# A change to a kernel

A Trainium2 kernel in Tile. Each change is traced through the code before it is run; then its result is given, and at the end why.

## The inputs

From the reference program:

~~~python
D_MODEL = 2048
BATCH = 1
SEQ = 256
DEPTH = 1
EPS = 1e-6
GLA_HEADS = 8
GLA_DV = D_MODEL // 2 // GLA_HEADS
GLA_DK = GLA_DV // 2
GLA_GATE_RANK = 16
GLA_GATE_NORMALIZER = 16.0
GLA_CHUNK = 64
MOBA_HEADS = 8
MOBA_HEAD_DIM = D_MODEL // 2 // MOBA_HEADS
MOBA_BLOCK = 256
MOBA_TOPK = 3
MOBA_QCHUNK = 32
ROPE_THETA = 500000.0
ROPE_DIMS = MOBA_HEAD_DIM // 4
PEER_HEADS = 8
PEER_N_KEYS = 128
PEER_N_EXPERTS = PEER_N_KEYS * PEER_N_KEYS
PEER_QUERY_DIM = 256
PEER_TOPK = 16
PEER_TOKEN_CHUNK = 128
IN_SPLITS = (GLA_HEADS * GLA_DK, GLA_HEADS * GLA_DK, GLA_HEADS * GLA_DV, GLA_HEADS * GLA_DV, GLA_GATE_RANK,
             MOBA_HEADS * MOBA_HEAD_DIM, MOBA_HEADS * MOBA_HEAD_DIM, MOBA_HEADS * MOBA_HEAD_DIM)
IN_WIDTH = sum(IN_SPLITS)
MIX_WIDTH = GLA_HEADS * GLA_DV + MOBA_HEADS * MOBA_HEAD_DIM
kernel_name = "hybrid_gla_moba_peer_adaln"
_drawn_inputs = setup_inputs
def setup_inputs(seed: int = 0) -> dict:
    key = jax.random.key(seed)
    ks = jax.random.split(key, 16)
    D = D_MODEL
    nrm = lambda k, shape, s: jax.random.normal(k, shape, jnp.float32) * s
    return {
        "x": nrm(ks[0], (BATCH, SEQ, D), 1.0),
        "c": nrm(ks[1], (BATCH, D), 1.0),
        "positions": jnp.broadcast_to(jnp.arange(SEQ, dtype=jnp.int32)[None, :], (BATCH, SEQ)),
        "w_ada": nrm(ks[2], (D, 6 * D), 0.5 * D ** -0.5),
        "b_ada": nrm(ks[3], (6 * D,), 0.01),
        "norm1_g": 1.0 + nrm(ks[4], (D,), 0.02),
        "w_in": nrm(ks[5], (D, IN_WIDTH), D ** -0.5),
        "gla_w_a2": nrm(ks[6], (GLA_GATE_RANK, GLA_HEADS * GLA_DK), GLA_GATE_RANK ** -0.5),
        "gla_b_a": nrm(ks[7], (GLA_HEADS * GLA_DK,), 0.1),
        "gla_norm_g": 1.0 + nrm(ks[8], (GLA_DV,), 0.02),
        "moba_q_norm_g": 1.0 + nrm(ks[9], (MOBA_HEAD_DIM,), 0.02),
        "moba_k_norm_g": 1.0 + nrm(ks[10], (MOBA_HEAD_DIM,), 0.02),
        "w_out": nrm(ks[11], (MIX_WIDTH, D), MIX_WIDTH ** -0.5),
        "norm2_g": 1.0 + nrm(ks[12], (D,), 0.02),
        "peer_w_q": nrm(ks[13], (D, PEER_HEADS * PEER_QUERY_DIM), D ** -0.5),
        "peer_sub_keys": nrm(ks[14], (PEER_HEADS, 2, PEER_N_KEYS, PEER_QUERY_DIM // 2), (PEER_QUERY_DIM // 2) ** -0.5),
        "peer_u": nrm(jax.random.fold_in(ks[15], 0), (PEER_N_EXPERTS, D), D ** -0.5),
        "peer_v": nrm(jax.random.fold_in(ks[15], 1), (PEER_N_EXPERTS, D), 1.0),
    }
def setup_inputs(seed=0):
    import zlib
    import numpy as np
    out = dict(_drawn_inputs(seed))
    spreads = {}
    factors = {'norm1_g': 3.979,
     'gla_b_a': 3.576,
     'gla_norm_g': 16.518,
     'moba_q_norm_g': 23.573,
     'moba_k_norm_g': 8.0,
     'norm2_g': 8.0}
    for name, (base, spread) in spreads.items():
        noise = np.random.default_rng([zlib.crc32(name.encode()), seed]).standard_normal(out[name].shape)
        drawn = base * np.exp(spread * noise) if base else spread * noise
        out[name] = __import__('jax').numpy.asarray(drawn.astype(out[name].dtype))
    for name, factor in factors.items():
        out[name] = (out[name] * factor).astype(out[name].dtype)
    return out
~~~

## The kernel

This version passes the check below. Parts that the changes do not touch are left out, as marked.

~~~python
import math
from contextlib import ExitStack
import numpy as np
import concourse.bass as bass
import concourse.tile as tile
from concourse import mybir
from concourse._compat import with_exitstack
F32 = mybir.dt.float32
F32R = mybir.dt.float32r
F16 = mybir.dt.float16
I32 = mybir.dt.int32
U32 = mybir.dt.uint32
AF = mybir.ActivationFunctionType
OP = mybir.AluOpType
AX = mybir.AxisListType
PSUM = bass.MemoryType.PSUM
D = 2048
T = 256
KB = D // 128
EPS = 1e-6
NJ = 128
LOPOOL = True
ADA_AT = (15, 18, 21, 24, 27, 30, 48, 51, 54, 57, 60, 80, 83, 86, 89, 92)
AHEAD = 16
EARLY = 4
ATLAST = 1
ROOM = 8
IDLE = 1
START = 2
SPLITS = 3
LOADS = 7
EARLYX = 4
WFIRST = 5
WMORE = 2
ON_V = (121,)
ANGLES = 12
SMALL = 2
FIRSTS = (8, 21, 42, 55)
ROPES = (65, 66, 69, 73)
ATTENDS = (76, 79, 79, 83, 85, 86)
GLA = 90
SILU = 98
GATE = 104
RESID = 111
LEAD = -30
SLOPE = 20
MORE = 42
GATE_SCALE = 4096.0
NEG = -3.0e38
MASKED = -1.0e30
def _pieces(value, bits, n):
    out, rest = [], value
    for _ in range(n - 1):
        e = math.floor(math.log2(abs(rest)))
        step = 2.0 ** (e - bits + 1)
        p = math.trunc(rest / step) * step
        out.append(p)
        rest -= p
    out.append(float(np.float32(rest)))
    return out
@with_exitstack
def hybrid_layer(ctx, tc, x, c, c_row, pos, w_ada, w_gate, b_cols, n1g, w_in, w_ga, wa2, ba, gla_g, q_g, k_g,
                 w_out, n2g, w_q, keys, u, v, out, dbg=None):
    nc = tc.nc
    V, S, G, P = nc.vector, nc.scalar, nc.gpsimd, nc.tensor
    consts = ctx.enter_context(tc.tile_pool(name="consts", bufs=1))
    hTp = ctx.enter_context(tc.tile_pool(name="hTp", bufs=4))
    dram = ctx.enter_context(tc.tile_pool(name="dram", bufs=1, space=bass.MemoryType.DRAM))
    ctx.enter_context(tc.manual_schedule(engines={mybir.EngineType.SP}))
    def dump(name, ap):
        if dbg and name in dbg:
            nc.sync.dma_start(out=dbg[name], in_=ap)
    def const(shape, dtype, name):
        return consts.tile(shape, dtype, name=name)
    ccol = const([128, KB], F32, "ccol")
    jp = const([128, 128], F32, "jp")
    G.iota(jp, pattern=[[1, 128]], base=0, channel_multiplier=-1, allow_small_or_imprecise_dtypes=True)
    ident = const([128, 128], F32, "ident")
    V.tensor_scalar(ident, jp, 0.0, None, op0=OP.is_equal)
    ones = const([128, 128], F32, "ones")
    V.memset(ones, 1.0)
    io128 = const([128, 128], F16, "io128")
    G.iota(io128, pattern=[[1, 128]], base=0, channel_multiplier=0, allow_small_or_imprecise_dtypes=True)
    io16 = const([128, 16], F32, "io16")
    G.iota(io16, pattern=[[1, 16]], base=0, channel_multiplier=0, allow_small_or_imprecise_dtypes=True)
    nhalf = const([128, 16], F32, "nhalf")
    V.memset(nhalf, -0.5)
# ... lines 88 to 92 left out
    def load(src, pool, width=2048):
        raw = pool.tile([128, width], F32, name="raw")
        if len(src.shape) == 3:
            nc.sync.dma_start(out=raw.rearrange("p (b n) -> p b n", b=src.shape[1]), in_=src)
        else:
            nc.sync.dma_start(out=raw, in_=src)
        return raw
    def rstd_of(pool, ss, n, width, tag):
        r = pool.tile([128, n], F32, name=tag, tag=tag)
        G.tensor_scalar(r, ss, 1.0 / width, EPS, op0=OP.mult, op1=OP.add)
        G.tensor_tensor(r, r, nhalf[:, :n], op=OP.pow)
        return r
    clock = {"PE": 0.0}
    def pe(out, lhs, rhs, **kw):
        clock["PE"] += rhs.free_size() / 1000 * (0.422 if rhs.dtype == F32R else 0.836)
        P.matmul(out, lhs, rhs, **kw)
    def mm3(ps, lh, ll, rh, rl, start, stop):
        pe(ps, lh, rh, start=start, stop=False)
        pe(ps, lh, rl, start=False, stop=False)
        pe(ps, ll, rh, start=False, stop=stop)
    sc = const([128, KB], F32, "sc")
    def ada_step(ch, b, acc, raw):
        for k in range(2):
            kb = 2 * b + k
            w = raw[:, 512 * k:512 * (k + 1)]
            if kb == 0:
                V.tensor_scalar(acc, w, sc[:, 0:1], None, op0=OP.mult)
            else:
                V.scalar_tensor_tensor(acc, w, sc[:, kb:kb + 1], acc, op0=OP.mult, op1=OP.add)
    def ada_end(ch, acc, ps):
        with tc.high_priority():
            for k in range(4):
                pe(ps[:, k:k + 1], acc[:, 128 * k:128 * (k + 1)], ones[:, 0:1], start=True, stop=True)
            V.tensor_tensor(mod[:, 4 * ch:4 * ch + 4], ps[:, 0:4], bcol[:, 4 * ch:4 * ch + 4], op=OP.add)
    def split_hi(r, pool=None, tag="hl"):
        t = (pool or hlp).tile([128, 2, 1024], F32R, name="hl", tag=tag)
        S.activation(t[:, 0], r, AF.Copy)
        return t
    def split_lo(r, t, eng):
        eng.tensor_tensor(t[:, 1], r, t[:, 0].bitcast(F32), op=OP.subtract)
        return t
    def split(r, eng):
        return split_lo(r, split_hi(r), eng)
    def shifted(k0, n, zT, which):
        full = w4([128, n, T], "full")
        for k in range(n):
            V.tensor_scalar(full[:, k], zT[:, k], acol[:, which, k0 + k:k0 + k + 1],
                            mod[:, 48 * which + k0 + k:48 * which + k0 + k + 1], op0=OP.mult, op1=OP.add)
        return full
    def hi_of(full, t=None, k0=0, n=4):
        if t is None:
            t = hTp.tile([128, 2, 4, T], F32R, name="hT")
        S.activation(t[:, 0, k0:k0 + n], full, AF.Copy)
        return t
    def lo_of(full, t, k0=0, n=4):
        V.tensor_tensor(t[:, 1, k0:k0 + n], full, t[:, 0, k0:k0 + n].bitcast(F32), op=OP.subtract)
        return t
    def a_cols(which, k0, n=4):
        V.scalar_tensor_tensor(acol[:, which, k0:k0 + n], mod[:, 48 * which + 16 + k0:48 * which + 16 + k0 + n],
                               1.0, ncol[:, which, k0:k0 + n], op0=OP.add, op1=OP.mult)
    front = ExitStack()
    pj = ctx.enter_context(tc.tile_pool(name="pj", bufs=1))
    rawp = ctx.enter_context(tc.tile_pool(name="rawp", bufs=6))
    hlp = ctx.enter_context(tc.tile_pool(name="hl1", bufs=4))
    adap = front.enter_context(tc.tile_pool(name="adap", bufs=3))
    c1 = front.enter_context(tc.tile_pool(name="c1", bufs=1))
    wk = front.enter_context(tc.tile_pool(name="wk", bufs=2))
    psA = front.enter_context(tc.tile_pool(name="psA", bufs=2, space=PSUM))
    def w4(shape, name, dtype=F32):
        return wk.tile(shape, dtype, name=name, tag="w4", bufs=3)
    def w2(shape, name, dtype=F32):
        return wk.tile(shape, dtype, name=name, tag="w2", bufs=3)
    def mm_ps(name="mm"):
        return psA.tile([128, 512], F32, name=name, tag="mm", bufs=4)
    def tp_ps(name="tp"):
        return psA.tile([128, 512], F32, name=name, tag="tp", bufs=2)
    def at_ps(name="at"):
        return psA.tile([128, 512], F32, name=name, tag="at", bufs=2)
    def big(name, slot):
        return pj.tile([128, 2048], F32, name=name, tag=f"pj{slot}")
    EN = mybir.EngineType
    ordered = ExitStack()
    ordered.enter_context(tc.manual_schedule(engines={EN.PE, EN.DVE, EN.Activation, EN.Pool}))
    def pair_of(name):
        t = hTp.tile([128, 2, 2048], F32, name=name, tag="x2", bufs=1)
        return [t[:, 0], t[:, 1]]
    scb = c1.tile([128, 2048], F32, name="scb")
    modp = c1.tile([128, 2, 80], F32, name="modp")
    crow = big("crow", 5)[0:1]
    nc.sync.dma_start(out=crow, in_=c_row)
    chunks = [0, 4, 1, 5, 2, 6, 3, 7, 8, 9, 10, 11, 12, 16, 13, 17, 14, 18, 15, 19]
    groups = [(0, 2), (16, 2), (2, 2), (18, 2)] + [(4 * ch, 4) for ch in chunks[2:]]
    columns = [(m + i, hf) for m, n in groups for i in range(n) for hf in range(2)]
    ends = {(m + n - 1, 1): slice(m, m + n) for m, n in groups}
    coming, ada = [], {"loaded": 0, "done": 0}
    def ada_load():
        if ada["loaded"] < len(columns):
            m, hf = columns[ada["loaded"]]
            coming.append((load(w_ada[m, hf], adap, 1024), m, hf))
            ada["loaded"] += 1
    def ada_op():
        if not coming:
            return
        raw, m, hf = coming.pop(0)
        V.scalar_tensor_tensor(raw, raw, 1.0, scb[:, 1024 * hf:1024 * (hf + 1)], op0=OP.mult, op1=OP.mult,
                               accum_out=modp[:, hf, m:m + 1])
        ada["done"] += 1
        ms = ends.get((m, hf))
        if ms:
            V.tensor_tensor(mod[:, ms], modp[:, 0, ms], modp[:, 1, ms], op=OP.add)
            V.tensor_tensor(mod[:, ms], mod[:, ms], bcol[:, ms], op=OP.add)
        ada_load()
    def ada_until(n):
        while ada["done"] < n:
            ada_op()
    sums = [(n, [(0, hf)]) for hf in range(2) for n in range(12)] + [(n, [(1, 0), (1, 1)]) for n in range(12)]
    sums += [(n, [(q, 0), (q, 1)]) for q in (2, 3) for n in range(6)] + [(n, [(2, 0), (2, 1), (3, 0), (3, 1)]) for n in range(6, 12)]
    items = [("in", q, n, hf, group) for n, group in sums for q, hf in group]
    items += [("out", 0, n, i) for n in range(4) for i in range(4)]
    items += [None] * IDLE
    items += [("out", 1, n, i) for n in range(4) for i in range(4)]
    weights_in = [it for it in items if it]
    raws, parts = [], []
    def w_load():
        if len(raws) < len(weights_in):
            kind, q, n, i = weights_in[len(raws)][:4]
            raws.append(load(w_in[n, q, i] if kind == "in" else w_out[q, n, i // 2, i % 2], rawp, 1024))
    def w_split(eng=G):
        if len(parts) < len(weights_in):
            parts.append(split(raws[len(parts)], eng))
    xs = pair_of("x")
    nc.sync.dma_start(out=xs[0], in_=x[0:128])
    ada_load()
# ... lines 226 to 228 left out
    for n in range(4):
        ps = mm_ps("cb")
        P.matmul(ps, ones[0:1], crow[:, 512 * n:512 * (n + 1)], start=True, stop=True)
        S.activation(scb[:, 512 * n:512 * (n + 1)], ps, AF.Silu)
    nc.sync.dma_start(out=bcol, in_=b_cols)
    nc.sync.dma_start(out=ncol[:, 0], in_=n1g)
    cmask = c1.tile([128, 128], F32, name="cmask")
    V.tensor_scalar(cmask, jp, 0.0, MASKED, op0=OP.is_gt, op1=OP.mult)
    low = c1.tile([128, 128], F32, name="low")
    V.tensor_scalar(low, jp, 0.0, 0.0625, op0=OP.is_ge, op1=OP.mult)
    V.memset(low[0:64, 64:128], 0.0)
    upp = c1.tile([128, 128], F32, name="upp")
    V.tensor_scalar(upp, jp, 0.0, 0.0625, op0=OP.is_lt, op1=OP.mult)
    V.memset(upp[64:128, 0:64], 0.0)
    allow = c1.tile([128, 128], U32, name="allow")
    V.tensor_scalar(allow, low, 0.0, None, op0=OP.is_gt)
    chunk_of = c1.tile([128, 2], F32, name="chunk_of")
# ... lines 246 to 248 left out
    ss = [wk.tile([128, 2], F32, name="ssh") for _ in range(2)]
    for i in range(START):
        ada_op()
    for tt in range(2):
        for hf in range(2):
            S.activation(w4([128, 1024], "sq"), xs[tt][:, 1024 * hf:1024 * (hf + 1)], AF.Square, accum_out=ss[tt][:, hf:hf + 1])
    rs = []
    for tt in range(2):
        V.tensor_tensor(ss[tt][:, 0:1], ss[tt][:, 0:1], ss[tt][:, 1:2], op=OP.add)
        for _ in range(2 - 2 * tt):
# ... lines 259 to 262 left out
    zTt = [hTp.tile([128, 2048], F32, name=name, tag="hT") for name in ("zTa", "zTb")]
    def turn_x(p2s):
        for p2 in p2s:
            ps = tp_ps()
            for k in range(2):
                for tt in range(2):
                    kb = 2 * p2 + k
                    P.transpose(ps[:, 256 * k + 128 * tt:256 * k + 128 * (tt + 1)], xs[tt][:, 128 * kb:128 * (kb + 1)], ident)
            S.activation(zTt[p2 // 4][:, 512 * (p2 % 4):512 * (p2 % 4 + 1)], ps, AF.Copy)
            yield
    for _ in turn_x(range(EARLYX)):
# ... lines 274 to 278 left out
    h1 = [None] * 4
    def first_h(q, k0=0, n=4):
        ada_until(16 * q + 4 * (k0 + n))
        a_cols(0, 4 * q + k0, n)
        zT4 = zTt[q // 2][:, 1024 * (q % 2):1024 * (q % 2 + 1)].rearrange("p (k t) -> p k t", k=4)
        full = shifted(4 * q + k0, n, zT4[:, k0:k0 + n], 0)
        yield
        h1[q] = hi_of(full, h1[q], k0, n)
        yield
        lo_of(full, h1[q], k0, n)
    def run(gen):
        for _ in gen:
            pass
    for _ in range(WMORE):
# ... lines 293 to 296 left out
    wa2t = c1.tile([32, 512], F32, name="wa2t")
    glag = c1.tile([128, 128], F32, name="glag")
    qkg = c1.tile([128, 2, 32], F32, name="qkg")
    qkcol = c1.tile([128, 2], F32, name="qkcol")
# ... lines 301 to 305 left out
    gahl = c1.tile([128, 2, KB * 16], F32R, name="gahl")
    ga = c1.tile([128, 2, 16], F32, name="ga")
    def small_loads():
        D_ = nc.sync
# ... lines 310 to 329 left out
    cs = c1.tile([128, 2, 2, 16], F32, name="cs")
    tabs = c1.tile([128, 2, 2, 4, 16], F32, name="tabs")
    freq = c1.tile([128, 16], F32, name="freq")
# ... lines 333 to 335 left out
    posf = c1.tile([128, 2], F32, name="posf")
    ang = c1.tile([128, 2, 2, 16], F32, name="ang")
    kk = c1.tile([128, 2, 2, 16], F32, name="kk")
    magic = 1.5 * 2.0 ** 23
    def reduce_by(a, k, period, bits, n):
        V.tensor_scalar(k, a, 1.0 / period, magic, op0=OP.mult, op1=OP.add)
        V.tensor_scalar(k, k, magic, None, op0=OP.subtract)
        for p in _pieces(period, bits, n):
            V.scalar_tensor_tensor(a, k, -p, a, op0=OP.mult, op1=OP.add)
# ... lines 345 to 364 left out
    held = {}
    def project(q, n, hf, group, part):
        first, last = (q, hf) == group[0], (q, hf) == group[-1]
        if first:
# ... lines 369 to 402 left out
    mixm = [hTp.tile([128, 2, 4, T], F32R, name="mixm", tag="hT") for _ in range(2)]
    scale = 128.0 ** -0.5
    def rope(tt, i):
# ... lines 406 to 410 left out
        ss8 = wk.tile([128, 8], F32, name="ss8")
# ... lines 412 to 434 left out
    def attend(tt, h0):
        nk, nh = tt + 1, 4 // (tt + 1)
# ... lines 437 to 447 left out
        mx = wk.tile([128, nh], F32, name="mx")
        V.tensor_reduce(mx, sm, AX.X, OP.max, negate=True)
        yield
        den = wk.tile([128, nh], F32, name="den")
# ... lines 452 to 475 left out
    gaT = c1.tile([32, T], F32, name="gaT")
    V.memset(gaT, 1.0)
    mixg = []
    def gate_silu():
        for tt in range(2):
            g2 = gg[:, 1024 * tt:1024 * (tt + 1)]
            S.activation(g2, g2, AF.Silu)
        yield
        for tt in range(2):
            g3 = gg[:, 1024 * tt:1024 * (tt + 1)].rearrange("p (h d) -> p h d", h=8)
            V.tensor_tensor(g3, g3, glag[:, None, :].to_broadcast([128, 8, 128]), op=OP.mult)
            yield
    def gla():
# ... lines 489 to 544 left out
        decs = wk.tile([128, 2, 8], F32, name="dec")
# ... lines 546 to 552 left out
        before = [states[0][:, 0], states[0][:, 1], states[1][:, 0], states[1][:, 1]]
        V.memset(before[0], 0.0)
        pas = []
        def scores(tt, par):
            pa = at_ps("pa")
            qdT, kdT = gTT[:, 1024 * tt:1024 * tt + 512], gTT[:, 1024 * tt + 512:1024 * (tt + 1)]
            rows = slice(64 * par, 64 * par + 64)
            for h in range(4):
                cols = slice(128 * h, 128 * (h + 1))
                pe(pa[:, cols], kdT[rows, cols], qdT[rows, cols], start=True, stop=True)
            return pa
        def masked(tt, par, pa):
            am = quarter(tt, par)
            V.memset(am, 0.0)
            V.copy_predicated(am.rearrange("p (h l) -> p h l", h=4), allow[:, None, :].to_broadcast([128, 4, 128]),
                              pa.rearrange("p (h l) -> p h l", h=4))
        def update(cc):
            tt, trow = cc // 2, slice(64 * (cc % 2), 64 * (cc % 2 + 1))
            pup = tp_ps("pup")
            for hh in range(8):
                rows = slice(64 * (hh % 2), 64 * (hh % 2) + 64)
                pe(pup[rows, 128 * (hh // 2):128 * (hh // 2 + 1)], quarter(tt, 3)[trow, 64 * hh:64 * (hh + 1)],
                         gv[trow, 1024 * tt + 128 * hh:1024 * tt + 128 * (hh + 1)], start=True, stop=True)
            return pup
        def updated(cc, pup):
            for hp in range(4):
                hs, dc = slice(128 * hp, 128 * (hp + 1)), 2 * hp + cc % 2
                V.scalar_tensor_tensor(before[cc + 1][:, hs], before[cc][:, hs], decs[:, cc // 2, dc:dc + 1], pup[:, hs],
                                       op0=OP.mult, op1=OP.add)
        def read(tt):
            qdT = gTT[:, 1024 * tt:1024 * tt + 512]
            po_ = [at_ps("po0"), at_ps("po1")]
            for hh in range(8):
                par, slot = hh % 2, hh // 2
                rows, ocol = slice(64 * par, 64 * par + 64), slice(128 * slot, 128 * (slot + 1))
                for cc in range(2):
                    pe(po_[par][64 * cc:64 * (cc + 1), ocol], qdT[rows, 128 * slot + 64 * cc:128 * slot + 64 * (cc + 1)],
                             before[2 * tt + cc][rows, ocol], start=True, stop=False)
                pe(po_[par][:, ocol], quarter(tt, par)[:, 128 * slot:128 * (slot + 1)],
                         gv[:, 1024 * tt + 128 * hh:1024 * tt + 128 * (hh + 1)], start=False, stop=True)
            return po_
        def taken(tt, po_):
            oo = w4([128, 8, 128], "oo")
            sq = ges[tt][:, 0:1024].rearrange("p (h d) -> p h d", h=8)
            for par in range(2):
                o3 = po_[par].rearrange("p (h d) -> p h d", h=4)
                S.activation(oo.rearrange("p (h b) d -> p b h d", b=2)[:, par], o3, AF.Copy)
                S.activation(sq.rearrange("p (h b) d -> p b h d", b=2)[:, par], o3, AF.Square)
            return oo, sq
        def normed(tt, oo, sq):
            ss8 = wk.tile([128, 8], F32, name="ss8")
# ... lines 604 to 633 left out
        mixg.extend(hTp.tile([128, 2, 4, T], F32R, name="mixg", tag="hT") for _ in range(2))
        t0 = taken(0, po0)
# ... lines 636 to 638 left out
        masked(1, 1, pas[1])
        n0 = normed(0, *t0)
        next(n0)
        yield
        po1 = read(1)
        next(n0)
        yield
        t1 = taken(1, po1)
        next(n0)
        yield
        n1 = normed(1, *t1)
        next(n1)
        run(n0)
        yield
        next(n1)
        yield
        next(n1)
        yield
        run(n1)
    ssx = c1.tile([128, 2, 4], F32, name="ssx")
    x2 = pair_of("x2")
    gate1 = []
    def gate_one():
        ada_until(96)
        gate1.append(big("gate1", 3))
        for q in range(4):
            dg = w2([128, 512], "dg")
            for k in range(4):
                V.tensor_scalar(dg[:, 128 * k:128 * (k + 1)], ident, mod[:, 32 + 4 * q + k:33 + 4 * q + k], None, op0=OP.mult)
            yield
            ps = tp_ps("g1")
            pe(ps, ones, dg, start=True, stop=True)
            S.activation(gate1[0][:, 512 * q:512 * (q + 1)], ps, AF.Copy)
    def out_project(half, n, i, part):
# ... lines 673 to 685 left out
        def after():
            for tt in range(2):
                t = x2[tt][:, ns]
                if half == 0:
                    S.activation(t, pss[tt], AF.Copy)
                else:
                    g = w2([128, 512], "gated")
                    V.tensor_tensor(g, pss[tt], gate1[0][:, ns], op=OP.mult)
                    V.tensor_tensor(t, t, g, op=OP.add)
                    S.activation(g, t, AF.Square, accum_out=ssx[:, tt, n:n + 1])
            if half == 1:
                active.append(turned(n))
        return after
    def residual():
        for n in range(4):
            ns = slice(512 * n, 512 * (n + 1))
            xr = [w2([128, 512], "xr") for _ in range(2)]
            for tt in range(2):
                S.dma_start(out=xr[tt], in_=x[128 * tt:128 * (tt + 1), ns])
            yield
            for tt in range(2):
                t = x2[tt][:, ns]
                V.tensor_tensor(t, t, gate1[0][:, ns], op=OP.mult)
                V.tensor_tensor(t, t, xr[tt], op=OP.add)
    z2 = []
    def turned(n):
        if n % 2 == 0:
            z2.append(big("z2", n).rearrange("p (k t) -> p k t", k=8))
        yield
        yield
        for k2 in range(2):
            ps = tp_ps()
            for k in range(2):
                for tt in range(2):
                    kb = 4 * n + 2 * k2 + k
                    P.transpose(ps[:, 256 * k + 128 * tt:256 * k + 128 * (tt + 1)], x2[tt][:, 128 * kb:128 * (kb + 1)], ident)
            k0 = 4 * (n % 2) + 2 * k2
            S.activation(z2[n // 2][:, k0:k0 + 2], ps.rearrange("p (k t) -> p k t", k=2), AF.Copy)
    begins = [(SMALL, small_loads()), (ANGLES, angle_steps()), (1, turn_x(range(EARLYX, 8))), (GLA, gla()), (SILU, gate_silu()), (GATE, gate_one()),
              (RESID, residual())]
# ... lines 726 to 728 left out
    active, after, at = [], None, 0
    while len(parts) < SPLITS:
        w_split()
    for step, it in enumerate(items):
        if it:
            while len(raws) < min(len(weights_in), at + LOADS):
                w_load()
            w_split(V if step in ON_V else G)
            nxt = (project if it[0] == "in" else out_project)(*it[1:], parts[at])
            at += 1
        else:
            nxt = None
        while coming and 1.456 * (len(raws) + ada["loaded"]) + LEAD < clock["PE"] + (SLOPE * step + MORE * max(0, step - 58)) / 100:
            ada_op()
        if after:
            after()
        after = nxt
        active += [g for at_, g in begins if at_ == step]
        active = [g for g in active if next(g, g) is not g]
    if after:
        after()
    for g in active:
        run(g)
    if dbg:
        for i, m in enumerate(mixg + mixm):
            dump(f"mix{i}", m.bitcast(F32))
    ktile = big("keys", 4)
    S.dma_start(out=ktile, in_=keys)
    selt = big("sel", 5)
    rs = []
    for tt in range(2):
        ss1 = wk.tile([128, 1], F32, name="ss")
        V.tensor_reduce(ss1, ssx[:, tt], AX.X, OP.add)
        rs.append(rstd_of(wk, ss1, 1, D, "rs"))
    ada_op()
# ... lines 764 to 766 left out
    rows = at_ps("rows")
    pe(rows[:, 0:T], ones, dg, start=True, stop=True)
    h2 = []
    for q in range(4):
# ... lines 771 to 773 left out
        t = hTp.tile([128, 2, 4, T], F32R, name="hT")
# ... lines 775 to 786 left out
    if dbg:
        for tt in range(2):
            dump(f"x2_{tt}", x2[tt])
        for q in range(4):
            dump(f"h2_{q}", h2[q].bitcast(F32))
# ... lines 792 to 795 left out
    def q_head(h, mid=None):
        qt = adap.tile([128, 2, T], F32, name="qt", tag="raw")
        order = [(cc, hf) for hf in range(2) for cc in range(2)] if h == 0 else [(cc, hf) for cc in range(2) for hf in range(2)]
        parts, pq = {}, {}
        for cc, hf in order:
            if h == 0 or hf == 0:
                for f in ((hf,) if h == 0 else range(2)):
                    parts[cc, f] = split(load(w_q[2 * h + cc, f], rawp, 1024), (G, V)[cc * f])
            if hf == 0:
                pq[cc] = mm_ps("pq")
        runs = [(cc, 4 * i) for i in range(4) for cc in range(2)] if h == 0 else [(cc, 4 * i) for cc in range(2) for i in range(4)]
        for cc, k0 in runs:
            for kb in range(k0, k0 + 4):
                pt_ = parts[cc, kb // 8]
                cs_ = slice(128 * (kb % 8), 128 * (kb % 8 + 1))
                hq = h2[kb // 4]
                mm3(pq[cc][:, 0:T], pt_[:, 0, cs_], pt_[:, 1, cs_], hq[:, 0, kb % 4], hq[:, 1, kb % 4], kb == 0, kb == KB - 1)
            if mid and (cc, k0) == (0, 4):
                mid()
            if k0 == 12:
                S.activation(qt[:, cc], pq[cc][:, 0:T], AF.Copy)
        return qt
    def top_k(h, qt, pair):
        ipos, indf = pair
        for tt in range(2):
            ps = at_ps("sps")
            for cc in range(2):
                P.matmul(ps[:, 128 * cc:128 * (cc + 1)], qt[:, cc, 128 * tt:128 * (tt + 1)],
                         ktile[:, 128 * (2 * h + cc):128 * (2 * h + cc + 1)], start=True, stop=True)
            tk = w4([128, 3, 256], "tk")
            sv = tk[:, 0].rearrange("p (c k) -> p c k", c=2)
# ... lines 827 to 831 left out
            val = wk.tile([128, 2, 16], F32, name="val")
            ind = wk.tile([128, 2, 16], U32, name="ind")
# ... lines 834 to 850 left out
    def pick(h, pair):
# ... lines 852 to 857 left out
        V.tensor_copy(ab[:, 0:2], rc)
        row, col, t0, t1 = (ab[:, i] for i in range(4))
        V.scalar_tensor_tensor(t0, row, 9.0, col, op0=OP.is_ge, op1=OP.mult)
        V.tensor_scalar(t1, row, 1.0, 8.0, op0=OP.is_equal, op1=OP.mult)
        V.tensor_tensor(row, row, t0, op=OP.add)
        V.tensor_tensor(col, col, t0, op=OP.subtract)
        V.tensor_scalar(row, row, 1.0, 0.0, op0=OP.subtract, op1=OP.max)
        V.tensor_tensor(col, col, t1, op=OP.add)
        eqs = []
        for tt in range(2):
            for cc in range(2):
                eq = w2([128, 2, 16, 16], "eq")
                V.tensor_tensor(eq, ab[:, cc, 32 * tt:32 * (tt + 1)].rearrange("p (h k) -> p h k", h=2)[:, :, :, None].to_broadcast([128, 2, 16, 16]),
                                io16[:, None, None, :].to_broadcast([128, 2, 16, 16]), op=OP.is_equal)
                G.tensor_tensor(eq, eq, indf[:, tt, cc, :, None, :].to_broadcast([128, 2, 16, 16]), op=OP.mult)
                eqs.append((eq, sel[:, tt, cc, 16 * h:16 * (h + 2)].rearrange("p (h k) -> p h k", h=2)))
        return eqs
    def picked(eqs):
        for eq, o in eqs:
            V.tensor_reduce(o, eq, AX.X, OP.add)
    gels = [big(f"gel{i}", i).rearrange("p (j t) -> p j t", j=8) for i in range(2)]
    def gel_of(j):
        return gels[j % AHEAD // 8][:, j % 8]
    def u_half(j, hf):
        return split(load(u[j, :, 1024 * hf:1024 * (hf + 1)], rawp, 1024), G)
    def u_steps(j, place, parts=None):
        pa = place("pa")
        for kb in range(KB):
            if kb % 8 == 0:
                part = parts[kb // 8] if parts else u_half(j, kb // 8)
            cs_ = slice(128 * (kb % 8), 128 * (kb % 8 + 1))
            hq = h2[kb // 4]
            mm3(pa[:, 0:T], part[:, 0, cs_], part[:, 1, cs_], hq[:, 0, kb % 4], hq[:, 1, kb % 4], kb == 0, kb == KB - 1)
            if kb == KB - 1:
                S.activation(gel_of(j), pa[:, 0:T], AF.Gelu)
            if kb % 2:
                yield
    def u_block(j, place, parts=None):
        for _ in u_steps(j, place, parts):
            pass
    kept = dram.tile([2, 128, 2048], F32, name="kept")
    ctx.enter_context(tc.manual_schedule(engines={mybir.EngineType.PE}))
    qts, pair, eqs = {0: q_head(0)}, None, []
    def rank(h):
        nonlocal pair, eqs
        if h % 2 == 0:
            b0 = 1280 + 192 * (h // 2 % 2)
            pair = (selt[:, b0:b0 + 64].bitcast(U32).rearrange("p (t h k) -> p t h k", t=2, h=2),
                    selt[:, b0 + 64:b0 + 192].rearrange("p (t c h k) -> p t c h k", t=2, c=2, h=2))
        top_k(h, qts.pop(h), pair)
        picked(eqs)
        eqs = pick(h - 1, pair) if h % 2 else []
    for h in range(8):
        early = h < min(ROOM, 7)
        if h < 7:
            qts[h + 1] = q_head(h + 1, (lambda: rank(h)) if early else None)
        else:
            for j in range(ATLAST):
                u_block(j, mm_ps)
        if h == 1:
            for tt in range(2):
                nc.sync.dma_start(out=kept[tt], in_=x2[tt])
        if not early:
            rank(h)
    picked(eqs)
    for j in range(ATLAST, EARLY):
        u_block(j, mm_ps)
    for tt in range(2):
        ex = wk.tile([128, 8, 16], F32, name="ex")
        V.tensor_tensor(ex, tv[tt], tv[tt][:, :, 0:1].to_broadcast([128, 8, 16]), op=OP.subtract)
        S.activation(ex, ex, AF.Exp)
        den = wk.tile([128, 8], F32, name="ss8")
        V.tensor_reduce(den, ex, AX.X, OP.add)
        V.reciprocal(den, den)
        V.tensor_tensor(sel[:, tt, 2].rearrange("p (h k) -> p h k", h=8), ex,
# ... lines 933 to 935 left out
            P.transpose(ps[:, 128 * i:128 * (i + 1)], sel[:, tt, i], ident)
        ts = slice(128 * tt, 128 * (tt + 1))
        V.tensor_copy(idx[:, :, ts], ps[:, 0:256].rearrange("p (c t) -> p c t", c=2))
        V.tensor_scalar(ghl[:, ts, 0], ps[:, 256:384], GATE_SCALE, None, op0=OP.mult)
        V.scalar_tensor_tensor(ghl[:, ts, 1], ps[:, 256:384], GATE_SCALE, ghl[:, ts, 0], op0=OP.mult, op1=OP.subtract)
        if dbg:
            dump(f"sel{tt}", sel[:, tt])
    front.close()
    gp = ctx.enter_context(tc.tile_pool(name="gp", bufs=1, reuse_waits="tile"))
    dk = ctx.enter_context(tc.tile_pool(name="dk", bufs=2, reuse_waits="tile"))
    psU = ctx.enter_context(tc.tile_pool(name="psU", bufs=1, space=PSUM, reuse_waits="tile"))
    own = [(0, 0), (1, 0), (1, 1), (2, 0), (3, 0), (3, 1)]
    banks = ["out%d%d" % o for o in own[:2]] + ["A", "rot"] + ["out%d%d" % o for o in own[2:]]
    def bank(tag, name=None, shape=(128, 512)):
        return psU.tile(list(shape), F32, name=name or tag, tag=tag)
    units = {}
    def unit(n):
        if n not in units:
            if n % 3 < 2:
                units[n] = gp.tile([128, 16, T], F32, name="G", tag=f"G{n % 3}")
            else:
                units[n] = hTp.tile([128, 16, T], F32, name="G", tag="x2", bufs=1)
        return units[n]
    def g_hot(j0, nj, t0):
        nt = 256 // nj
        eqj = dk.tile([128, nt, nj], F16, name="eqj")
        V.tensor_tensor(eqj, io128[:, None, j0:j0 + nj].to_broadcast([128, nt, nj]),
                        idx[:, 1, t0:t0 + nt, None].to_broadcast([128, nt, nj]), op=OP.is_equal)
        p2 = dk.tile([128, nt, 2, nj], F16, name="p2")
        V.tensor_tensor(p2, eqj[:, :, None, :].to_broadcast([128, nt, 2, nj]),
                        ghl[:, t0:t0 + nt, :, None].to_broadcast([128, nt, 2, nj]), op=OP.mult)
        p1 = []
        for t8 in range(nt // 8):
            p1.append(dk.tile([128, 8, 128], F16, name="p1"))
            V.tensor_tensor(p1[-1], io128[:, None, :].to_broadcast([128, 8, 128]),
                            idx[:, 0, t0 + 8 * t8:t0 + 8 * (t8 + 1), None].to_broadcast([128, 8, 128]), op=OP.is_equal)
        return j0, nj, t0, p1, p2
    def g_mm(hot, tag):
        j0, nj, t0, p1, p2 = hot
        pg = bank(tag, "pg", (128, 256 // nj, 2, nj))
        for t in range(256 // nj):
            P.matmul(pg[:, t].rearrange("p s j -> p (s j)"), p1[t // 8][:, t % 8], p2[:, t].rearrange("p s j -> p (s j)"),
                     start=True, stop=True)
        return j0, nj, t0, pg
    def g_sum(j0, nj, t0, pg):
        for n in range(nj // 16):
            V.tensor_reduce(unit(j0 // 16 + n)[:, :, t0:t0 + 256 // nj],
                            pg[:, :, :, 16 * n:16 * (n + 1)].rearrange("p t s j -> p j t s"), AX.X, OP.add)
    for t in banks:
        bank(t)
    unit(0)
    def rest():
        for j in range(EARLY, AHEAD - 1):
            yield from u_steps(j, lambda name: bank(("A", "out30")[j % 2], name))
    steps, total, done = rest(), 8 * (AHEAD - 1 - EARLY), 0
    for ch in range(16):
        g_sum(*g_mm(g_hot(0, 16, 16 * ch), ("rot", "out31")[ch % 2]))
        while done < total * (ch + 1) // 16:
            next(steps)
            done += 1
    pout, acc = {}, {}
    for o in own:
        pout[o] = bank("out%d%d" % o)
    order = [(0, 1), (0, 0), (1, 0), (2, 1), (1, 1), (2, 0), (3, 0), (3, 1)]
    accs = big("accs", 5)
    for o in order:
        if o not in pout:
            acc[o] = accs[:, 512 * len(acc):512 * (len(acc) + 1)]
    parts, wts, pending = {}, {}, None
    def v_hi(j, hf):
        raw = load(v[j, :, 1024 * hf:1024 * (hf + 1)], rawp, 1024)
        parts[j, hf] = split_hi(raw, *((pj, f"pj{2 + (2 * j + hf) % 3}") if j < NJ - 1 else ()))
        return raw
    def weights(j, raw):
        wf = dk.tile([128, T], F32, name="wf")
        V.scalar_tensor_tensor(wf, gel_of(j), 1.0 / GATE_SCALE, unit(j // 16)[:, j % 16], op0=OP.mult, op1=OP.mult)
        wt = dk.tile([128, 2, T], F32R, name="wt")
        S.activation(wt[:, 0], wf, AF.Copy)
        split_lo(raw, parts[j, 0], V)
        V.tensor_tensor(wt[:, 1], wf, wt[:, 0].bitcast(F32), op=OP.subtract)
        wts[j] = wt
    groups = {0: (16, 32), 32: (48, 32), 64: (80, 32), 96: (112, 16)}
    def pieces(step):
        if step // 32 * 32 not in groups or step % 32 >= 16:
            return [None, None]
        j0, nj = groups[step // 32 * 32]
        t0 = 16 * (step % 32)
        return [lambda t=t0 + 256 // nj * i: g_hot(j0, nj, t) for i in range(nj // 16)] + [None] * (2 - nj // 16)
    first, second = pieces(0)
    pending, later = g_mm(first(), "rot"), second()
    ctx.enter_context(tc.manual_schedule(engines={mybir.EngineType.DVE, mybir.EngineType.Activation}))
    ups = {}
    def u_prep(j):
        if j < NJ:
            ups[j] = [u_half(j, hf) for hf in range(2)]
    u_prep(AHEAD - 1)
    weights(0, v_hi(0, 0))
    gate2 = None
    for j in range(NJ - 1):
        raws = [v_hi(j, 1)]
        u_prep(j + AHEAD)
        if j + 2 < NJ:
            raws.append(v_hi(j + 1, 0))
        if j + AHEAD - 1 < NJ:
            u_block(j + AHEAD - 1, lambda name: bank("A", name), ups.pop(j + AHEAD - 1))
        first, second = pieces(j + 1)
        if pending:
            g_sum(*pending)
            pending = None
        q = j - (NJ - 14)
        if j == NJ - 16:
            back = pair_of("back")
            for tt in range(2):
                nc.sync.dma_start(out=back[tt], in_=kept[tt])
        if 0 <= q < 4:
            if q == 0:
                gate2 = gp.tile([128, 2048], F32, name="gate2", tag="G0")
            dg = dk.tile([128, 512], F32, name="ada_acc", bufs=1)
            for k in range(4):
                V.tensor_scalar(dg[:, 128 * k:128 * (k + 1)], ident, mod[:, 80 + 4 * q + k:81 + 4 * q + k], None, op0=OP.mult)
            ps = bank("A", "g2")
            P.matmul(ps, ones, dg, start=True, stop=True)
            S.activation(gate2[:, 512 * q:512 * (q + 1)], ps, AF.Copy)
        split_lo(raws[0], parts[j, 1], G if second and LOPOOL else V)
        hot = first and first()
        wt = wts.pop(j)
        for i, (n, tt) in enumerate(order):
            js = [(j, wt)] if j < NJ - 2 else [(j, wt), (j + 1, wts[j + 1])]
            if (n, tt) in pout:
                ps, st, sp = pout[n, tt], j == 0, j == NJ - 2
            else:
                ps, st, sp = bank("rot"), True, True
            rs, ts = slice(512 * (n % 2), 512 * (n % 2 + 1)), slice(128 * tt, 128 * (tt + 1))
            for j_, w_ in js:
                pt_ = parts[j_, n // 2]
                mm3(ps, w_[:, 0, ts], w_[:, 1, ts], pt_[:, 0, rs], pt_[:, 1, rs], st and j_ == j, sp and j_ == js[-1][0])
            if (n, tt) in acc:
                if j == 0:
                    V.tensor_copy(acc[n, tt], ps)
                else:
                    V.tensor_tensor(acc[n, tt], acc[n, tt], ps, op=OP.add)
            if j == NJ - 2:
                ns = slice(512 * n, 512 * (n + 1))
                if i % 4 == 0:
                    fin = big("fin", i // 4)
                f = fin[:, 512 * (i % 4):512 * (i % 4 + 1)]
                V.tensor_tensor(f, acc[n, tt] if (n, tt) in acc else ps, gate2[:, ns], op=OP.mult)
                (G, V)[i % 2].tensor_tensor(f, f, back[tt][:, ns], op=OP.add)
                nc.sync.dma_start(out=out[128 * tt:128 * (tt + 1), ns], in_=f)
            if i == 1 and later:
                later = g_mm(later, "A")
            if i == 1 and j + 2 < NJ and not later:
                weights(j + 1, raws[1])
            if i == 3 and later:
                g_sum(*later)
                weights(j + 1, raws[1])
        later = None
        if hot:
            pending = g_mm(hot, "rot")
        later = second and second()
        if j == NJ - 3:
            raws = [v_hi(NJ - 1, hf) for hf in range(2)]
            weights(NJ - 1, raws[0])
            split_lo(raws[1], parts[NJ - 1, 1], G)
        if j - 1 in ADA_AT and ADA_AT.index(j - 1) % 4 == 3:
            ada_end(20 + ADA_AT.index(j - 1) // 4, ada["acc"], bank("rot", "ada_ps"))
        if j in ADA_AT:
            a = ADA_AT.index(j)
            if a % 4 == 0:
                ada["acc"] = dk.tile([128, 512], F32, name="ada_acc", bufs=1)
            for k in range(2):
                ada_step(a // 4, 2 * (a % 4) + k, ada["acc"], load(w_gate[a // 4, 2 * (a % 4) + k], rawp, 1024))
def layout(inputs):
    a = {k: np.asarray(v) for k, v in inputs.items()}
    cc = np.ascontiguousarray
    cols = lambda t: cc(t.reshape(-1, 128).T)
    w_in = a["w_in"]
    main = np.concatenate([w_in[:, 3088:6160], w_in[:, 0:3072]], axis=1)
    return {
        "x": cc(a["x"].reshape(T, D)),
        "c": cc(a["c"].reshape(128, KB)),
        "c_row": cc(a["c"].reshape(1, D)),
        "pos": cc(a["positions"].reshape(2, 128).T),
        "w_ada": cc(a["w_ada"][:, :10240].reshape(2, 1024, 80, 128).transpose(2, 0, 3, 1)),
        "w_gate": cc(a["w_ada"][:, 10240:].reshape(128, 8, 2, 4, 512).transpose(3, 1, 0, 2, 4)).reshape(4, 8, 128, 1024),
        "b_cols": cols(a["b_ada"]),
        "n1g": cols(a["norm1_g"]),
        "w_in": cc(main.reshape(4, 2, 2, 128, 12, 512).transpose(4, 0, 1, 3, 2, 5)).reshape(12, 4, 2, 128, 1024),
        "w_ga": cc(w_in[:, 3072:3088].reshape(KB, 128, 16).transpose(1, 0, 2)).reshape(128, KB * 16),
        "wa2": cc(a["gla_w_a2"]),
        "ba": cc(a["gla_b_a"].reshape(1, 512)),
        "gla_g": cc(a["gla_norm_g"].reshape(1, 128)),
        "q_g": cc(a["moba_q_norm_g"].reshape(1, 128)),
        "k_g": cc(a["moba_k_norm_g"].reshape(1, 128)),
        "w_out": cc(a["w_out"].reshape(2, 2, 2, 2, 128, 4, 512)[::-1].transpose(0, 5, 1, 2, 4, 3, 6)).reshape(2, 4, 2, 2, 128, 1024),
        "n2g": cols(a["norm2_g"]),
        "w_q": cc(a["peer_w_q"].reshape(2, 8, 128, 16, 128).transpose(3, 0, 2, 1, 4)).reshape(16, 2, 128, 1024),
        "keys": cc(a["peer_sub_keys"].reshape(16, 128, 128).transpose(2, 0, 1)).reshape(128, 2048),
        "u": cc(a["peer_u"].reshape(128, 128, KB, 128).transpose(1, 3, 2, 0)).reshape(128, 128, 2048),
        "v": cc(a["peer_v"].reshape(128, 128, D).transpose(1, 0, 2)),
    }
def kernel(**inputs):
# ... lines 1138 to 1141 left out
    for name, a in layout(inputs).items():
        arrays[f"in_{name}_dram"] = a
        args.append(nc.dram_tensor(f"in_{name}_dram", a.shape, mybir.dt.from_np(a.dtype), kind="ExternalInput").ap())
    args.append(nc.dram_tensor("out_0_dram", (T, D), F32, kind="ExternalOutput").ap())
# ... lines 1146 to 1150 left out
~~~

## The check

Each version is built for the chip and then run in the instruction-level simulator with its race detector on. The run must end, and the outputs must be finite and agree with the reference within bounds. A version can fail by a data race, a semaphore race, a deadlock, NaN or inf, wrong values, a read of memory that it has not written, or a refusal by the build. The simulator fills memory that was never written with NaN and refuses most reads of bytes that still belong to an earlier tile. Tile gives a tile its slot at its first write; tiles of one tag take their slots in the order in which the code first writes them, while other ready work may be reordered; a deadlock over slots is found when the kernel is built.

## Change 1, to the kernel above

~~~diff
--- before.py
+++ after.py
@@ -19,8 +19,8 @@
 KB = D // 128
 EPS = 1e-6
 NJ = 128
-LOPOOL = True
-ADA_AT = (15, 18, 21, 24, 27, 30, 48, 51, 54, 57, 60, 80, 83, 86, 89, 92)
+GROUPS = ((0, 16), (16, 24), (40, 24), (64, 24), (88, 24), (112, 16))
+HEAD = 4
 AHEAD = 16
 EARLY = 4
 ATLAST = 1
@@ -879,7 +879,7 @@
     def gel_of(j):
         return gels[j % AHEAD // 8][:, j % 8]
     def u_half(j, hf):
-        return split(load(u[j, :, 1024 * hf:1024 * (hf + 1)], rawp, 1024), G)
+        return split(load(u[j, :, 1024 * hf:1024 * (hf + 1)], rawp, 1024), G if j < EARLY else V)
     def u_steps(j, place, parts=None):
         pa = place("pa")
         for kb in range(KB):
@@ -948,16 +948,22 @@
     banks = ["out%d%d" % o for o in own[:2]] + ["A", "rot"] + ["out%d%d" % o for o in own[2:]]
     def bank(tag, name=None, shape=(128, 512)):
         return psU.tile(list(shape), F32, name=name or tag, tag=tag)
-    units = {}
-    def unit(n):
-        if n not in units:
-            if n % 3 < 2:
-                units[n] = gp.tile([128, 16, T], F32, name="G", tag=f"G{n % 3}")
+    group_of = [n for n, (_, nj) in enumerate(GROUPS) for _ in range(nj)]
+    gates = {}
+    def gates_of(n):
+        if n not in gates:
+            if n % 2:
+                gates[n] = [(0, 16, hTp.tile([128, 16, T], F32, name="G", tag="x2", bufs=1)),
+                            (16, 8, pj.tile([128, 8, T], F32, name="G", tag="pj5"))]
             else:
-                units[n] = hTp.tile([128, 16, T], F32, name="G", tag="x2", bufs=1)
-        return units[n]
-    def g_hot(j0, nj, t0):
-        nt = 256 // nj
+                gates[n] = [(0, 24, gp.tile([128, 24, T], F32, name="G", tag="G"))]
+        return gates[n]
+    def gate_of(j):
+        n = group_of[j]
+        k = j - GROUPS[n][0]
+        return next(t[:, k - k0] for k0, nk, t in gates_of(n) if k0 <= k < k0 + nk)
+    def g_hot(n, t0, nt):
+        j0, nj = GROUPS[n]
         eqj = dk.tile([128, nt, nj], F16, name="eqj")
         V.tensor_tensor(eqj, io128[:, None, j0:j0 + nj].to_broadcast([128, nt, nj]),
                         idx[:, 1, t0:t0 + nt, None].to_broadcast([128, nt, nj]), op=OP.is_equal)
@@ -969,38 +975,31 @@
             p1.append(dk.tile([128, 8, 128], F16, name="p1"))
             V.tensor_tensor(p1[-1], io128[:, None, :].to_broadcast([128, 8, 128]),
                             idx[:, 0, t0 + 8 * t8:t0 + 8 * (t8 + 1), None].to_broadcast([128, 8, 128]), op=OP.is_equal)
-        return j0, nj, t0, p1, p2
+        return n, t0, nt, p1, p2
     def g_mm(hot, tag):
-        j0, nj, t0, p1, p2 = hot
-        pg = bank(tag, "pg", (128, 256 // nj, 2, nj))
-        for t in range(256 // nj):
+        n, t0, nt, p1, p2 = hot
+        pg = bank(tag, "pg", (128, nt, 2, GROUPS[n][1]))
+        for t in range(nt):
             P.matmul(pg[:, t].rearrange("p s j -> p (s j)"), p1[t // 8][:, t % 8], p2[:, t].rearrange("p s j -> p (s j)"),
                      start=True, stop=True)
-        return j0, nj, t0, pg
-    def g_sum(j0, nj, t0, pg):
-        for n in range(nj // 16):
-            V.tensor_reduce(unit(j0 // 16 + n)[:, :, t0:t0 + 256 // nj],
-                            pg[:, :, :, 16 * n:16 * (n + 1)].rearrange("p t s j -> p j t s"), AX.X, OP.add)
+        return n, t0, nt, pg
+    def g_sum(n, t0, nt, pg):
+        for k0, nk, t in gates_of(n):
+            nk = min(nk, GROUPS[n][1] - k0)
+            if nk > 0:
+                V.tensor_reduce(t[:, 0:nk, t0:t0 + nt], pg[:, :, :, k0:k0 + nk].rearrange("p t s j -> p j t s"), AX.X, OP.add)
     for t in banks:
         bank(t)
-    unit(0)
+    gates_of(0)
     def rest():
         for j in range(EARLY, AHEAD - 1):
             yield from u_steps(j, lambda name: bank(("A", "out30")[j % 2], name))
     steps, total, done = rest(), 8 * (AHEAD - 1 - EARLY), 0
     for ch in range(16):
-        g_sum(*g_mm(g_hot(0, 16, 16 * ch), ("rot", "out31")[ch % 2]))
+        g_sum(*g_mm(g_hot(0, 16 * ch, 16), ("rot", "out31")[ch % 2]))
         while done < total * (ch + 1) // 16:
             next(steps)
             done += 1
-    pout, acc = {}, {}
-    for o in own:
-        pout[o] = bank("out%d%d" % o)
-    order = [(0, 1), (0, 0), (1, 0), (2, 1), (1, 1), (2, 0), (3, 0), (3, 1)]
-    accs = big("accs", 5)
-    for o in order:
-        if o not in pout:
-            acc[o] = accs[:, 512 * len(acc):512 * (len(acc) + 1)]
     parts, wts, pending = {}, {}, None
     def v_hi(j, hf):
         raw = load(v[j, :, 1024 * hf:1024 * (hf + 1)], rawp, 1024)
@@ -1008,21 +1007,39 @@
         return raw
     def weights(j, raw):
         wf = dk.tile([128, T], F32, name="wf")
-        V.scalar_tensor_tensor(wf, gel_of(j), 1.0 / GATE_SCALE, unit(j // 16)[:, j % 16], op0=OP.mult, op1=OP.mult)
+        V.scalar_tensor_tensor(wf, gel_of(j), 1.0 / GATE_SCALE, gate_of(j), op0=OP.mult, op1=OP.mult)
         wt = dk.tile([128, 2, T], F32R, name="wt")
         S.activation(wt[:, 0], wf, AF.Copy)
         split_lo(raw, parts[j, 0], V)
         V.tensor_tensor(wt[:, 1], wf, wt[:, 0].bitcast(F32), op=OP.subtract)
         wts[j] = wt
-    groups = {0: (16, 32), 32: (48, 32), 64: (80, 32), 96: (112, 16)}
+    calls = {}
+    for n in range(1, len(GROUPS)):
+        nt = 8 if GROUPS[n][1] > 16 else 16
+        todo = [(n, t0, nt) for t0 in range(0, T, nt)]
+        steps = list(range(GROUPS[n - 1][0], GROUPS[n][0] - 1))
+        if n == 1:
+            todo = todo[HEAD:]
+        for i, step in enumerate(steps):
+            calls[step] = todo[len(todo) * i // len(steps):len(todo) * (i + 1) // len(steps)]
+            assert len(calls[step]) <= 2
+    light = [j for j in range(14, NJ - 20) if len(calls.get(j, ())) < 2]
+    ada_at = {light[i * len(light) // 32]: i for i in range(32)}
     def pieces(step):
-        if step // 32 * 32 not in groups or step % 32 >= 16:
-            return [None, None]
-        j0, nj = groups[step // 32 * 32]
-        t0 = 16 * (step % 32)
-        return [lambda t=t0 + 256 // nj * i: g_hot(j0, nj, t) for i in range(nj // 16)] + [None] * (2 - nj // 16)
+        c = calls.get(step, [])
+        return [(lambda a=a: g_hot(*a)) for a in c] + [None] * (2 - len(c))
+    for i in range(HEAD):
+        g_sum(*g_mm(g_hot(1, 8 * i, 8), ("rot", "out31")[i % 2]))
+    pout, acc = {}, {}
+    for o in own:
+        pout[o] = bank("out%d%d" % o)
+    order = [(0, 1), (0, 0), (1, 0), (2, 1), (1, 1), (2, 0), (3, 0), (3, 1)]
+    accs = dk.tile([128, 1024], F32, name="accs", bufs=1)
+    for o in order:
+        if o not in pout:
+            acc[o] = accs[:, 512 * len(acc):512 * (len(acc) + 1)]
     first, second = pieces(0)
-    pending, later = g_mm(first(), "rot"), second()
+    pending, later = g_mm(first(), "rot"), second and second()
     ctx.enter_context(tc.manual_schedule(engines={mybir.EngineType.DVE, mybir.EngineType.Activation}))
     ups = {}
     def u_prep(j):
@@ -1030,7 +1047,6 @@
             ups[j] = [u_half(j, hf) for hf in range(2)]
     u_prep(AHEAD - 1)
     weights(0, v_hi(0, 0))
-    gate2 = None
     for j in range(NJ - 1):
         raws = [v_hi(j, 1)]
         u_prep(j + AHEAD)
@@ -1044,19 +1060,18 @@
             pending = None
         q = j - (NJ - 14)
         if j == NJ - 16:
-            back = pair_of("back")
+            last = gp.tile([128, 3, 2048], F32, name="back", tag="G")
+            back, gate2 = [last[:, 0], last[:, 1]], last[:, 2]
             for tt in range(2):
                 nc.sync.dma_start(out=back[tt], in_=kept[tt])
         if 0 <= q < 4:
-            if q == 0:
-                gate2 = gp.tile([128, 2048], F32, name="gate2", tag="G0")
             dg = dk.tile([128, 512], F32, name="ada_acc", bufs=1)
             for k in range(4):
                 V.tensor_scalar(dg[:, 128 * k:128 * (k + 1)], ident, mod[:, 80 + 4 * q + k:81 + 4 * q + k], None, op0=OP.mult)
             ps = bank("A", "g2")
             P.matmul(ps, ones, dg, start=True, stop=True)
             S.activation(gate2[:, 512 * q:512 * (q + 1)], ps, AF.Copy)
-        split_lo(raws[0], parts[j, 1], G if second and LOPOOL else V)
+        split_lo(raws[0], parts[j, 1], V)
         hot = first and first()
         wt = wts.pop(j)
         for i, (n, tt) in enumerate(order):
@@ -1096,15 +1111,14 @@
         if j == NJ - 3:
             raws = [v_hi(NJ - 1, hf) for hf in range(2)]
             weights(NJ - 1, raws[0])
-            split_lo(raws[1], parts[NJ - 1, 1], G)
-        if j - 1 in ADA_AT and ADA_AT.index(j - 1) % 4 == 3:
-            ada_end(20 + ADA_AT.index(j - 1) // 4, ada["acc"], bank("rot", "ada_ps"))
-        if j in ADA_AT:
-            a = ADA_AT.index(j)
-            if a % 4 == 0:
+            split_lo(raws[1], parts[NJ - 1, 1], V)
+        if j - 1 in ada_at and ada_at[j - 1] % 8 == 7:
+            ada_end(20 + ada_at[j - 1] // 8, ada["acc"], bank("rot", "ada_ps"))
+        if j in ada_at:
+            n, b = divmod(ada_at[j], 8)
+            if b == 0:
                 ada["acc"] = dk.tile([128, 512], F32, name="ada_acc", bufs=1)
-            for k in range(2):
-                ada_step(a // 4, 2 * (a % 4) + k, ada["acc"], load(w_gate[a // 4, 2 * (a % 4) + k], rawp, 1024))
+            ada_step(n, b, ada["acc"], load(w_gate[n, b], rawp, 1024))
 def layout(inputs):
     a = {k: np.asarray(v) for k, v in inputs.items()}
     cc = np.ascontiguousarray
~~~

### Trace

1. The diff, hunk by hunk.
 - Constants: `LOPOOL` and `ADA_AT` go; `GROUPS` and `HEAD = 4` come.
 - `u_half`: the low split moves from G to V for j >= 4.
 - `unit` becomes `gates_of`/`gate_of`: even groups in gp tag `G` ([128,24,256]), odd groups in hTp tag `x2` plus `pj5`.
 - `g_hot`, `g_mm` and `g_sum` take (n, t0, nt); `pg` becomes (128, nt, 2, nj).
 - `pout`/`acc` move below; `accs` moves from pj5 to dk.
 - `calls`, `light` and `ada_at` schedule the pieces and the ada steps; four HEAD pieces run up front.
 - `back` and `gate2` share a gp tile of tag `G`.
 - `split_lo` on `parts[j, 1]` always runs on V.
 - The tail does one `ada_step` per chosen j; `ada_end` writes bank `rot`.

2. `u_half` on V: the operands are SBUF, `raw` and `t[:, 0]`, and `split_hi` on ScalarE writes `t[:, 0]` earlier in the code. VectorE takes two SBUF inputs, so this is legal. Do the tiles start in different quadrants? They are 128-partition tiles that start at partition 0, which closes it.

3. Shapes. `pg` holds 8·2·24 = 384 fp32, or 1536 bytes, under the 2 KiB bank. Each matmul writes 48 columns, the last at 7·48 = 336 to 384. For 16-wide groups nt = 16 gives 16·2·16 = 512, exactly a bank. The Trainium skill's PSUM page limits one matmul output to one bank; both fit.

4. Does every gate cell have a writer before `gate_of` reads it? Group 0 is written by 16 calls of 16 tokens. Group 1 has 32 calls: 4 in HEAD and 28 over steps 0 to 14. A step s is made at iteration s-1; its first piece is summed at the start of iteration s and its second at i == 3 of iteration s, just before `weights(s+1)`. The last step, 14, ends at j = 14; group 1 is first read by `weights(16)` at j = 15. Group 2 fills steps 16 to 38 and is read at j = 39. Group 5 fills 88 to 110 and is read at j = 111. All are written in time.

5. Is an old group overwritten while live? Group 2 takes slot `G` at the j = 16 sum; group 0 was last read by `weights(15)` at j = 14. Group 3 takes `x2`/`pj5` at j = 40; group 1 was last read at j = 38. `last` takes `G` at j = 112; group 4 was last read by `weights(111)` at j = 110. Its size, 3·2048 = 6144 floats, equals 24·256. Group 1 takes `pj5` after `selt` and `x2` after the copy to `kept`; Tile orders each by the release. Group 5's `pj5` tile is never written, since nk = min(8, 0) = 0, and never read.

6. Space: gp drops from two 16 KiB tags to one of 24 KiB; dk gains 4 KiB of `accs`. The printed growth is negative.

7. The hot tiles: dk has two buffers of `p1`, and a nt = 16 call takes both. Can two such calls meet? Group 5 has 16 calls over 23 steps, at most one per step, and `g_mm` at the end of the iteration reads them. For nt = 8, a `later` and a `hot` take one `p1` each, which makes two. At j = 0, `calls[0]` is 28·1//15 = 1 call, so `second` is None and `second and second()` holds; `weights(1)` then runs at i == 1.

8. Now the ada steps. `light` collects j in 14..107 with fewer than two calls. Group 2's call counts over its 23 steps (floor differences of 32i/23) are two at i = 2, 5, 7, 10, 12, 15, 17, 20, 22 and one elsewhere. So `light` is 15, then 14 values from 16 to 37, then 39 (index 15), 14 values from 40 to 61, 63 (index 30), 14 values from 64 to 85, 87 (index 45), then 88..107: 66 in all. The keys `light[66i//32]` are distinct.

9. The ends of chunks: i = 7 gives index 462//32 = 14, j = 37, `ada_end` at 38. i = 15 gives 990//32 = 30, j = 63, `ada_end` at 64. i = 23 gives index 47, j = 89, `ada_end` at 90. i = 31 gives index 63, j = 105, `ada_end` at 106. `gate2` needs `mod` from j = 114 on, so the data is in time, and `ada_acc` is freed by then.

10. Does bank `rot` have a free slot at `ada_end`? psU has bufs=1, so `rot` is one bank. The iteration runs `pending = g_mm(hot, "rot")`, then `ada_end(..., bank("rot", "ada_ps"))`. The pending `pg` is released only by `g_sum(*pending)` in the next iteration. So the question is whether `hot` exists at 38, 64, 90 and 106.
 - j = 38: step 39 has no calls.
 - j = 90: step 91 is i = 3 of group 5, 48//23 = 2 and 64//23 = 2, none.
 - j = 106: step 107 is i = 19, 304//23 = 13 and 320//23 = 13, none.
 - j = 64: step 65 is i = 1 of group 4 (steps 64 to 86), 32//23 = 1 and 64//23 = 2, one call. `hot` exists.

11. Follow j = 64. PE writes `pg` into `rot`. The first matmul of `ada_end` needs `rot`, so it waits for the `tensor_reduce` of `g_sum` at j = 65. VectorE is under `manual_schedule`, so its order is that of the code: `V.tensor_tensor(mod[...], ps[:, 0:4], ...)` at the tail of j = 64 precedes that `g_sum`. That add reads `ada_ps`, which the waiting matmul must write. The cycle is: matmul, then `g_sum` releasing `rot`, then the `mod` add ahead of it on VectorE, then the matmul. Could `tc.high_priority()` break it? Raising the add or the matmul moves neither behind `g_sum`, and `pg` is first written ahead of `ada_ps` in tag `rot`. The cycle stands.

12. Was this met before? The old `ADA_AT` put `ada_end` at 25, 52, 81 and 93, where steps 26, 53, 82 and 94 have remainders 26, 21, 18 and 30 modulo 32, all at least 16, so no `hot` was pending. The new schedule has no such guard at 64.

13. Weighing: gate coverage, slot lifetimes, shapes and space all close. The slot cycle on `rot` at j = 64 follows from fixed numbers and holds on every schedule; it should be found when the kernel is built. The forecast is a deadlock.

Verdict before the run: it deadlocks (chance of passing: 4 in 100).

### Result

The version deadlocked.

~~~text
DeadlockException: Deadlock detected!
Tile raw_15603 (needed by I-15604, InstDMACopy from kernel.py::98) is waiting for a slot of tag 'raw' (without tag= or offset=, a tile's tag is its name) of pool 'rawp' (bufs=6); all of that tag's slots are held by raw_15469, raw_15473, raw_15478, raw_15483, raw_15594, raw_15598.
Tile ada_ps_15463 (needed by I-15464, InstMatmult from kernel.py::108) is waiting for a slot of tag 'rot' of pool 'psU' (bufs=1); all of that tag's slots are held by pg_15454.
If the tiles on a line above must be live at the same time, raise bufs= for their tag or give some of them another tag.
  line 1160, in kernel: with tile.TileContext(nc) as tc:
~~~

## Trying a fix

Steps 10 and 11 found it: pg_15454 holds the one slot of `rot`, and ada_ps_15463 waits for it at j = 64; the wait of raw_15603 follows from that. The patch can give `ada_ps` a bank free at the tail; `A` is free in every iteration.

~~~diff
--- before.py
+++ after.py
@@ -1114,5 +1114,5 @@
             split_lo(raws[1], parts[NJ - 1, 1], V)
         if j - 1 in ada_at and ada_at[j - 1] % 8 == 7:
-            ada_end(20 + ada_at[j - 1] // 8, ada["acc"], bank("rot", "ada_ps"))
+            ada_end(20 + ada_at[j - 1] // 8, ada["acc"], bank("A", "ada_ps"))
         if j in ada_at:
             n, b = divmod(ada_at[j], 8)
~~~

At the tail, the `u_block` tile in `A` has been read by the Gelu, and any `later` tile by the `g_sum` at i == 3, both earlier in code. The next `A` tile follows the `mod` add, so no cycle remains. No storage is added. The residual risk is a later fault that the stop at j = 64 hid, such as group 5's unwritten `pj5` tile or a race in the new gate layout; the traced lifetimes make it modest. Chance of passing: 85 in 100.

The patched version passed the check.

The run confirms that `ada_ps` in `A` removes the cycle, and the check found no further fault behind it; the patched version was not run on a chip. For the check, the patch cures the fault and keeps the whole change. The next tile in `A`, normally that of the next `u_block`, now waits for the `mod` add. Calling `ada_end` just before `pending = g_mm(hot, "rot")` would also break the cycle.

## Why change 1 failed

The rule is that tiles of one tag share its `bufs` slots, so when all of them are held a new tile waits until an earlier tile's readers are done; it comes from the description of Tile and from the message. With one slot, that reader must not stand behind work that needs the new tile on an engine under `manual_schedule`. The original kernel had the same tail call in `rot`; its fixed `ADA_AT` protected it, since no piece was pending there.

On a chip. The build stops while the instructions are being ordered, so no program exists and nothing reaches a chip.

The trace in hindsight. Steps 10 and 11 decided it, and both hold. The 66 `light` entries of step 8 and the places of step 9 recount correctly, and so do the old places and remainders in step 12. The wait of the `raw` tile was not foreseen, but it is likely a result of the same stuck VectorE add. The patched version supports the closings on gate coverage, slot lifetimes and space, since it keeps all those lines. Neither deciding step rested on left-out lines.

To carry over. When a change replaces a fixed schedule with a computed one, check at each point that takes a tile whether earlier tiles still unread can hold all slots of its tag, and whether the reader that would free one stands on an in-order engine behind work that needs the new tile. With `bufs=1`, one unread tile is enough.
